# A change to a kernel

A Trainium2 kernel in raw Bass. Each change is traced through the code before it is run; then its result is given, and at the end why.

## The inputs

From the reference program:

~~~python
D_MODEL = 1024
BATCH = 1
SEQ = 256
DEPTH = 2
N_MIXERS = 2
SB_HEADS = 16
SB_HEAD_DIM = D_MODEL // SB_HEADS
Q_BLOCK = 128
D_RNN = (D_MODEL * 5) // 4
LRU_BLOCKS = 10
LRU_BLOCK_W = D_RNN // LRU_BLOCKS
CONV_W = 4
LRU_C = 8.0
D_FF = ((8 * D_MODEL // 3 + 127) // 128) * 128
N_SUB = 3
MACARON_W = 0.5
EPS = 1e-6
N_SB_LAYERS = (DEPTH + 1) // 2
N_LRU_LAYERS = DEPTH // 2
DEPTH_2 = 4
CHUNK = 64
N_MIXERS_2 = 3
MLA_HEADS = 16
QK_NOPE = 64
QK_ROPE = 32
V_HEAD = 64
Q_LORA = 384
KV_LORA = 256
ROPE_THETA = 10000.0
CONV_WIDTH = 31
POOL_WINDOWS = (2, 4, 8, 16)
POOL_GROUPS = len(POOL_WINDOWS)
D_FF_2 = 4 * D_MODEL
NORM_EPS = 1e-6
NEG_INF = -1e30
_first_inputs = second_inputs
_narrow_inputs = second_inputs
_drawn_inputs = setup_inputs
def setup_inputs(seed=0):
    out = dict(first_inputs(seed))
    for name, value in second_inputs(seed + 1).items():
        if name != "x":
            out[name + "_2"] = value
    return out
def setup_inputs(seed=0):
    import zlib
    import numpy as np
    out = dict(_drawn_inputs(seed))
    spreads = {}
    factors = {'lru_b_r': 4.537}
    for name, (base, spread) in spreads.items():
        noise = np.random.default_rng([zlib.crc32(name.encode()), seed]).standard_normal(out[name].shape)
        drawn = base * np.exp(spread * noise) if base else spread * noise
        out[name] = __import__('jax').numpy.asarray(drawn.astype(out[name].dtype))
    for name, factor in factors.items():
        out[name] = (out[name] * factor).astype(out[name].dtype)
    return out
~~~

## The kernel

This version passes the check below. Parts that the changes do not touch are left out, as marked.

~~~python
from contextlib import ExitStack
import numpy as np
import concourse.bass as bass
from concourse import mybir
F32 = mybir.dt.float32
F32R = mybir.dt.float32r
I32 = mybir.dt.int32
ALU = mybir.AluOpType
ACT = mybir.ActivationFunctionType
AX_X = mybir.AxisListType.X
P = 128
D = 1024
S = 256
KD = D // P
# ... lines 15 to 18 left out
HEADS, DH = 16, 64
NOPE, ROPE, VH = 64, 32, 64
QL, KVL = 384, 256
# ... lines 22 to 27 stand in the diff
MODC = 3 * D
CH = 2048
PC = CH // 2
RAWS = 4
# ... lines 32 to 34 left out
FIRSTS = 7
# ... lines 36 to 38 left out
    for name, count in shapes:
# ... lines 40 to 42 left out
class Counts:
    def __init__(self):
        self.n = {}
    def get(self, what):
        return self.n.get(what, 0)
    def add(self, what, by):
        self.n[what] = self.get(what) + by
    def next(self, what):
        self.add(what, 1)
        return self.get(what) - 1
# ... lines 53 to 56 left out
def tiles(pair, width=2):
# ... lines 58 to 61 left out
def build(nc, t, out, stop=None):
    ctx = ExitStack()
    def sb(name, shape, dt=F32):
        return ctx.enter_context(nc.sbuf_tensor(name, shape, dt))
    def sem(name):
        return ctx.enter_context(nc.semaphore(name))
    with ctx:
# ... lines 69 to 74 left out
        tmp = sb("tmp", [P, KD, S])
        a_hi = sb("a_hi", [P, KD, S], F32R)
        a_lo = sb("a_lo", [P, KD, S], F32R)
        sig = sb("sig", [P, 2, 2, S])
        ev = sb("ev", [P, 2, 2, S])
        ones = sb("ones", [P, P])
# ... lines 81 to 83 left out
        eps_col = sb("eps_col", [P, 1])
        lsp = sb("lsp", [P, 6, NB])
        rms = sb("rms", [P, 2, S])
        inv = sb("inv", [P, 2, S])
        rope = sb("rope", [P, S])
# ... lines 89 to 91 left out
        low = sb("low", [P, HEADS, 2])
        total = sb("total", [P, HEADS, 2])
        part = sb("part", [P, HEADS, 2])
# ... lines 95 to 105 left out
        ROW, NROW = param_rows(vec)
        vectors = {name: as_rows(t[name]) for name, _ in vec}
        for name, count in vec:
# ... lines 109 to 113 left out
        def col(name, i, n=1):
            return cols[:, ROW[name] + i:ROW[name] + i + n]
# ... lines 116 to 134 left out
        def two(buf, m):
            return buf[:, 2 * (m % 3):2 * (m % 3) + 2, :]
# ... lines 137 to 152 left out
        v = place([("ph", [P, KD, PP], F32), ("pa", [P, KD, PP], F32), ("pb", [P, KD, PP], F32), ("pp", [P, KD, S], F32)])
# ... lines 154 to 162 stand in the diff
        bk = ctx.enter_context(nc.psum_tensor("bk", [P, 8, 512], F32))
        landed = [sem(f"landed{i}") for i in range(RAWS)]
        hi_ready = sem("hi_ready")
        lo_ready = sem("lo_ready")
        piece_used = sem("piece_used")
        bank_free = [sem("bank_free0"), sem("bank_free1")]
# ... lines 169 to 174 left out
        sq_ready = sem("sq_ready")
        mean_done = sem("mean_done")
        rms_ready = sem("rms_ready")
# ... lines 178 to 198 left out
        ohi_ready = sem("ohi_ready")
# ... lines 200 to 221 left out
        rope_in = sem("rope_in")
# ... lines 223 to 240 stand in the diff
        pool_done = sem("pool_done")
# ... lines 242 to 253 left out
        dve_step = sem("dve_step")
        pool_step = sem("pool_step")
# ... lines 256 to 258 left out
        CHUNKS = {"ffn1": 34, "sb": 16, "lru": 16, "mla": 14, "ffn2": 32, "conv": 12, "pool": 1}
        WJOBS = {"ffn1": 13, "sb": 8, "lru": 7, "mla": 12, "ffn2": 10, "conv": 7, "pool": 2}
        PAIRS = {"ffn1": 11, "ffn2": 16}
        GROUPS = {"ffn1": 2, "sb": 1, "mla": 1, "ffn2": 1}
        stages, c, w, hid, grp = [], 0, 0, 0, 1
# ... lines 264 to 283 left out
        for st in stages:
# ... lines 285 to 288 left out
        def split(p):
            h = p % 2
            whole = [(lambda o: o, lambda r: r[:, h * PC:h * PC + PC])]
            st = [z for z in stages if 2 * z["c"] <= p][-1]
# ... lines 293 to 305 stand in the diff
                n, wide, at, cw = (2 - h) * 4, NOPE + ROPE, h * 8 * (NOPE + ROPE), P
                e = NOPE
# ... lines 308 to 313 left out
        def sq_pair(q):
            return (sig, ev)[q // 2][:, q % 2, :, :]
# ... lines 316 to 328 left out
        def is_free(eng, w, i=0):
            eng.wait_ge(bank_free[w % 2], w // 2 + 1 + i)
        def is_read(eng, w, i=0):
            eng.wait_ge(bank_free[w % 2], w // 2 + 2 + i)
        def is_done(eng, c, i=0):
            eng.wait_ge(piece_used, OPS + 2 * c + 8 * i)
        def job_banks(w, n=4, width=S):
            return bk[:, 4 * (w % 2):4 * (w % 2) + n, 0:width]
# ... lines 337 to 340 left out
        def _(sp):
# ... lines 342 to 347 left out
            def some(c, w, kt, n, col0, wide):
                chunk(c, w[kt * P:(kt + n) * P, col0:col0 + wide].rearrange("(k p) m -> p k m", p=P),
                      lambda r: r[:, 0:n * wide].rearrange("p (k m) -> p k m", m=wide))
# ... lines 351 to 368 left out
            for st in stages:
# ... lines 370 to 404 left out
                            plain(c + 16 + 8 * m + k, w2, 4 * k, 4, 512 * m)
# ... lines 406 to 418 stand in the diff
                    for b in range(8):
                        narrow(c + b, t["conv_w_pw1_2"][0], b // 2 * 256 + (1 - b % 2) * D)
                    for b in range(4):
                        plain(c + 8 + b, t["conv_w_pw2_2"][0], 4 * (b % 2), 4, 512 * (b // 2))
                elif st["kind"] == "pool":
                    sp.wait_ge(lo_ready, 2 * c + 2)
                    for kt in range(2):
                        sp.dma_start(raw[:, c % RAWS, kt * PC:(kt + 1) * PC].rearrange("p (g m) -> p g m", m=256),
                                     t["pool_w_2"][0].rearrange("g (k p) m -> k p g m", p=P)[kt])\
                            .then_inc(landed[c % RAWS] if kt else pool_landed, 16)
# ... lines 429 to 432 left out
        def _(pool):
# ... lines 434 to 448 left out
            def mod_next(g, r):
                if r < KD:
                    mod_load(g, r)
                elif g < LAST_GROUP:
                    mod_load(g + 1, 0)
# ... lines 454 to 492 left out
            pool.memset(rrow[:, 1, :], 1.0).then_inc(pool_step, 1)
            pool.wait_ge(pool_step, 2)
# ... lines 495 to 499 left out
            pool.affine_select(out=tri[:, :], in_=one1[:, :], compare_op=ALU.is_ge, fill=0.0, base=0,
# ... lines 501 to 518 stand in the diff
                if st["kind"] == "ffn2":
                    g, n = st["groups"], st["hid"]
# ... lines 521 to 528 left out
                    if g:
# ... lines 530 to 544 stand in the diff
                        if n - CONV_DVE >= DIAGS:
# ... lines 546 to 588 left out
        def _(act):
# ... lines 590 to 592 left out
            def pieces(a, b, i=0):
                for p in range(a, b):
                    c = p // 2
                    if p >= NPIECE or p - 1 in double:
                        continue
                    act.wait_ge(piece_used, p + 1 + 8 * i)
                    act.wait_ge(landed[c % RAWS], 16 * (c // RAWS + 1) + 16 * i)
                    if st_pool and p == 2 * st_pool[0]["c"]:
                        act.wait_ge(pool_landed, 16)
                    for o, r in split(p):
                        ins = act.activation(o(w_hi[:, p % OPS, :]), r(raw[:, c % RAWS, :]), ACT.Copy)
                    ins.then_inc(hi_ready, 2 if p in double else 1)
            def squares(src, dst, n):
                for q in range(0, n, 2):
                    b = min(q + 2, n)
                    act.activation(dst[:, q:b, :], src[:, q:b, :], ACT.Square).then_inc(sq_ready, b - q)
# ... lines 609 to 619 left out
            def root(w, scale=1.0):
                act.wait_ge(mean_done, k.next("mean") + 1)
                act.activation(rms[:, k.next("root") % 2, :], job_flat(w, S), ACT.Sqrt, bias=eps_col[:, 0:1], scale=scale).then_inc(rms_ready, 1)
# ... lines 623 to 639 left out
            def y_gated(g, w, f, scale=None, bias=None):
                act.activation(tmp[:, f, :], job_banks(w + f // 4)[:, f % 4, :], ACT.Identity, bias=0.0 if bias is None else bias(f),
                               scale=mv_g[:, g, f:f + 1] if scale is None else scale(f)).then_inc(yg_ready, 1)
# ... lines 643 to 651 left out
            def y_tail(g, w, c, b1=None, b2=None):
# ... lines 653 to 659 left out
                for f, sq in ((4, 1), (4, 0), (5, 1), (5, 0), (6, 1), (7, 1), (6, 0), (7, 0)):
                    if sq:
                        tile(f)
                        y_square(w, f, bias=b1)
                    else:
                        y_gated(g, w, f, bias=b2)
# ... lines 666 to 675 stand in the diff
            act.activation(cact[:, KD:2 * KD], col("c_2", 0, KD), ACT.Silu)
            act.activation(lsp[:, 0, :], col("lru_lambda", 0, NB), ACT.Abs).then_inc(cact_ready, 1)
            act.wait_ge(cact_ready, 1)
            act.activation(lsp[:, 1, :], lsp[:, 0, :], ACT.Exp, scale=-1.0).then_inc(cact_ready, 1)
            pieces(0, 2)
            for st in stages:
                p, c, w, g = 2 * st["c"], st["c"], st["w"], st["n"]
                if after(g) == "first":
# ... lines 684 to 687 left out
                    act.activation(rope[NOPE:P, :], rs[NOPE:P, 0, :], ACT.Sin).then_inc(rope_ready, 1)
# ... lines 689 to 702 left out
                if st["kind"] == "ffn2":
# ... lines 704 to 706 left out
                    with act.Fori(0, 4) as i:
                        for b in range(2):
# ... lines 709 to 711 left out
                            for e in range(2):
                                if e:
                                    is_read(act, w + b, i)
                                else:
                                    act.wait_ge(prod_ready, 8 * st["nth"] + 2 * i + b + 1)
# ... lines 717 to 719 left out
                    y_first(g, w + 8, c + 24)
# ... lines 721 to 766 stand in the diff
                            h = m - 2
# ... lines 768 to 776 stand in the diff
                    y_tail(g, w + 10, c + 14)
                elif st["kind"] == "conv":
                    with act.Fori(0, 2) as i:
                        for b in range(2):
                            pieces(p + 4 + 4 * b, p + 8 + 4 * b, i)
                            is_done(act, c + 1 + 2 * b, i)
                            for e in range(2):
                                ins = act.activation(sig[:, b, e, :], job_banks(w + b)[:, e, :], ACT.Sigmoid,
                                                     bias=cols[:, bass.ds(4 * i + ROW["conv_b_pw1_2"] + KD + 2 * b + e, 1)])
                            ins.then_inc(csig_ready, 1)
                    for n in range(CONV_DVE, KD):
                        act.wait_ge(dw_done, n - CONV_DVE + 1)
                        act.activation(cacc[:, n, :], job_banks(w + 4)[:, n - CONV_DVE, :], ACT.Identity,
                                       bias=col("conv_b_dw_2", n)).then_inc(conv_act, 1)
# ... lines 791 to 903 left out
        def _(pe):
# ... lines 905 to 918 left out
                def go(wh, wl, xh, xl, first, last):
                    for m in range(4):
                        o = job_banks(w)[:, m, :]
                        s = slice(P * m, P * m + P)
                        pe.matmul(o, wh[:, s], xh, start=first, stop=False)
                        pe.matmul(o, wh[:, s], xl, start=False, stop=False)
                        ins = pe.matmul(o, wl[:, s], xh, start=False, stop=last)
                    return ins
                return go
            def by_token(w):
                def go(wh, wl, xh, xl, first, last):
                    for b in range(2):
                        o = job_banks(w, 2, 512)[:, b, :]
                        s = slice(P * b, P * b + P)
                        pe.matmul(o, xh[:, s], wh, start=first, stop=False)
                        pe.matmul(o, xh[:, s], wl, start=False, stop=False)
                        ins = pe.matmul(o, xl[:, s], wh, start=False, stop=last)
                    return ins
# ... lines 937 to 989 left out
            def gate_up(c, w, i, second=None, act_from=None):
                is_free(pe, w, i)
                for q in range(4):
# ... lines 993 to 1004 left out
                    ins.then_inc(piece_used, 1)
                    if second is not None and q == 1:
                        second()
            def mean(w, src, n, ready=None):
                is_free(pe, w)
                for j in range(n):
                    if ready is not None:
                        ready(j)
                    else:
                        pe.wait_ge(sq_ready, k.next("sq") + 1)
                    ins = pe.matmul(job_flat(w, S), ones[:, :], src(j), start=(j == 0), stop=(j == n - 1))
                ins.then_inc(mean_done, 1)
# ... lines 1017 to 1028 stand in the diff
                    ins.then_inc(o_done, 1)
                if h == HEADS - 1:
                    k.add("oact", HEADS // 2)
# ... lines 1032 to 1063 left out
            for st in stages:
# ... lines 1065 to 1082 left out
                elif st["kind"] == "mla":
                    C = (lambda f: cn_hi[:, f, :], lambda f: cn_lo[:, f, :])
                    nc_ = 3 * st["nth"]
                    def by_columns(w, starts):
                        def go(p, r, f, xs, first, last):
                            wh, wl = (z[:, p % OPS, :] for z in (w_hi, w_lo))
                            xh, xl = (z(f) for z in xs)
                            for m, a in enumerate(starts(r)):
                                o = job_banks(w)[:, m, :]
                                pe.matmul(o, wh[:, a:a + P], xh, start=first, stop=False)
                                pe.matmul(o, wh[:, a:a + P], xl, start=False, stop=False)
# ... lines 1094 to 1100 stand in the diff
                            p = 2 * (c + 2 * n) + q
                            pe.wait_ge(lo_ready, 2 * RAWS + p + 1)
                            for r in range(2):
                                if n == 0:
# ... lines 1105 to 1130 stand in the diff
                            wh, wl = (z[:, (p + r) % OPS, :] for z in (w_hi, w_lo))
                            xh, xl = (z(3 + r) for z in C)
                            for m in range(4):
                                o, s = job_banks(j)[:, m, :], slice(P * m, P * m + P)
                                pe.matmul(o, wh[:, s], xh, start=(r == 0), stop=False)
                                pe.matmul(o, wh[:, s], xl, start=False, stop=False)
# ... lines 1137 to 1142 stand in the diff
                                xh, xl = (z(3 + r)[:, P * a:P * a + P] for z in C)
                                o = job_banks(j + 1, 2, 512)[:, a, :]
                                pe.matmul(o, xh, wh, start=(r == 0), stop=False)
# ... lines 1146 to 1167 stand in the diff
                            pe.wait_ge(pn_ready, m0 + h + 1)
                            if h >= 1:
# ... lines 1170 to 1182 stand in the diff
                elif st["kind"] == "conv":
# ... lines 1184 to 1297 left out
        def _(dve):
# ... lines 1299 to 1302 left out
            def own(ins):
                ins.then_inc(dve_step, 1)
                return k.next("step") + 1
            def own_wait(n):
                dve.wait_ge(dve_step, n)
            def pieces(a, b, i=0):
                for p in range(a, b):
                    c = p // 2
                    if p >= NPIECE or p - 1 in double:
                        continue
                    dve.wait_ge(hi_ready, p + 1 + 8 * i)
                    for o, r in split(p):
                        ins = dve.tensor_tensor(o(w_lo[:, p % OPS, :]), r(raw[:, c % RAWS, :]),
                                                o(w_hi[:, p % OPS, :].bitcast(F32)), ALU.subtract)
                    ins.then_inc(lo_ready, 2 if p in double else 1)
# ... lines 1318 to 1351 left out
            def inverse():
                s = k.get("rms") % 2
                dve.wait_ge(rms_ready, k.next("rms") + 1)
                own_wait(own(dve.reciprocal(inv[:, s, :], rms[:, s, :])))
                return inv[:, s, :]
# ... lines 1357 to 1384 left out
            def post(p):
                if p is not None:
                    pieces(p + 2, p + 3)
                iv = inverse()
                n = KD * k.next("posts")
                step = []
                for q in range(5):
                    if q < 4:
                        dve.wait_ge(yg_ready, n + 2 * q + 2)
                        step.append(own(dve.tensor_tensor(tmp[:, 2 * q:2 * q + 2, :], tmp[:, 2 * q:2 * q + 2, :],
                                                          iv.unsqueeze(1).to_broadcast([P, 2, S]), ALU.mult)))
                    if q:
# ... lines 1397 to 1407 stand in the diff
                    dve.wait_ge(h_ready, k.next("h") + 1)
                    dve.tensor_copy(a_hi[:, 2 * q:2 * q + 2, :], tmp[:, 2 * q:2 * q + 2, :]).then_inc(ln_hi, 1)
            def residual(w, c, m, g):
                for j in range(4):
# ... lines 1412 to 1416 left out
                    dve.scalar_tensor_tensor(out=x[:, f, :], in0=job_banks(w)[:, j, :],
                                             scalar=mv_g[:, g, f:f + 1], in1=x[:, f, :],
                                             op0=ALU.mult, op1=ALU.add).then_inc(x_ready, 1)
# ... lines 1420 to 1462 left out
            for st in stages:
# ... lines 1464 to 1473 left out
                if st["kind"] == "ffn2":
                    n = st["hid"]
                    def two_jobs(i):
                        for b in range(2):
# ... lines 1478 to 1480 left out
                            for e in range(2):
                                dve.wait_ge(sig_ready, n + 2 * b + e + 1 + 4 * i)
                                dve.wait_ge(hid_ready, n + 2 * b + e + 1 + 4 * i)
                                dve.tensor_tensor(ev[:, e, :, :], sig[:, e, :, :], sig[:, e, :, :], ALU.mult)\
                                    .then_inc(bank_free[(w + b) % 2] if e else prod_ready, 1)
# ... lines 1486 to 1488 left out
                    for u in range(8):
                        pieces(p + 36 + 4 * u, p + 39 + 4 * u - u // 7)
                        if st["groups"]:
                            mod_add(st["groups"][0], 4 + u // 2, u % 2)
                        if u < 7:
# ... lines 1494 to 1563 stand in the diff
                    dve.wait_ge(cu_zero, 1)
# ... lines 1565 to 1576 left out
                    step = {}
# ... lines 1578 to 1753 left out
~~~

## The check

Each version is built for the chip and then run in the instruction-level simulator with its race detector on. The run must end, and the outputs must be finite and agree with the reference within bounds. A version can fail by a data race, a semaphore race, a deadlock, NaN or inf, wrong values, a read of memory that it has not written, or a refusal by the build. The simulator fills memory that was never written with NaN and refuses most reads of bytes that still belong to an earlier tile. The race detector takes semaphore waits and drains, with what follows from them, as order. Queue order serves between TensorE's matmuls and transposes, except in the row-tile case below; on another engine it does not order a compute instruction's write after an earlier compute instruction's read, whatever the distance. It also counts as data races, when nothing orders them, two engines on one PSUM bank and 32-partition quadrant, reads included; two matmuls from different row tiles of one tiling mode into one bank and quadrant; and two Pool instructions in which different Q7 cores both read or both write the same 16 partitions, the cores being counted from each operand's start partition. A wait on an engine's compute instruction covers its earlier compute instructions. Most reads of SBUF or PSUM bytes last written under another tensor's name are refused, padding included.

## Change 1, to the kernel above

~~~diff
--- before.py
+++ after.py
@@ -22,6 +22,7 @@
 TAPS, WIDTH = 4, 31
 EPS = 1e-6
 NEG = -1e30
+HIDE = -2.0 ** 100
 WINDOWS = (2, 4, 8, 16)
 PADP = WINDOWS[-1]
 THETA = 10000.0
@@ -154,9 +155,9 @@
         ph, pa, pb, pp = (v[n] for n in ("ph", "pa", "pb", "pp"))
         v = place([("qf", [P, HEADS, S], F32), ("kf", [P, HEADS, S], F32), ("mvt", [P, 2, D], F32),
                    ("cn", [P, 5, S], F32), ("cn_hi", [P, 5, S], F32R), ("cn_lo", [P, 5, S], F32R),
-                   ("seen", [P, 384], F32)])
-        qf, kf, mvt, cn, cn_hi, cn_lo, seen = (
-            v[n] for n in ("qf", "kf", "mvt", "cn", "cn_hi", "cn_lo", "seen"))
+                   ("unseen", [1, 512], F32), ("unseen_r", [1, 512], F32R)])
+        qf, kf, mvt, cn, cn_hi, cn_lo, unseen, unseen_r = (
+            v[n] for n in ("qf", "kf", "mvt", "cn", "cn_hi", "cn_lo", "unseen", "unseen_r"))
         mp = place([("under_mp", [P, 2 * HEADS * S + 2 * D], F32), ("mp", [P, 6, 384], F32)])["mp"]
         mpt = tmp[:, 0:6, :].rearrange("p k s -> p (k s)").rearrange("p (n q) -> p n q", q=384)
         oout = place([("oout", [P, 2, D], F32)])["oout"]
@@ -223,18 +224,17 @@
         rope_arg = sem("rope_arg")
         rope_ready = sem("rope_ready")
         kv_done = sem("kv_done")
-        ckv_out = sem("ckv_out")
+        cq_out = sem("cq_out")
+        c_normed = sem("c_normed")
+        late_made = sem("late_made")
         nope_out = sem("nope_out")
         cnh_ready = sem("cnh_ready")
         cn_ready = sem("cn_ready")
         qf_ready = sem("qf_ready")
         kr_ready = sem("kr_ready")
-        seen_ready = sem("seen_ready")
         s_done = sem("s_done")
-        sm_ready = sem("sm_ready")
         low_ready = sem("low_ready")
         p_ready = sem("p_ready")
-        part_ready = sem("part_ready")
         pn_ready = sem("pn_ready")
         pt_done = sem("pt_done")
         pt_ready = sem("pt_ready")
@@ -293,13 +293,13 @@
             c = p // 2 - st["c"]
             if st["kind"] != "mla" or c >= 10:
                 return whole
-            if c >= 8:
+            if 4 <= c < 6:
                 return [(lambda o, e=e: o[:, 512 * e:512 * e + 512].rearrange("p (h x) -> p h x", x=NOPE),
                          lambda r, e=e: r[:, h * PC:h * PC + PC].rearrange("p (h x) -> p h x", x=NOPE + VH)
                          [:, :, NOPE * e:NOPE * e + NOPE]) for e in range(2)]
+            if 2 <= c < 4:
+                return [(lambda o: o[:, 0:2 * QL], lambda r: r[:, h * 2 * QL:(h + 1) * 2 * QL])]
             if c < 2:
-                return [(lambda o: o[:, 0:2 * QL], lambda r: r[:, h * 2 * QL:(h + 1) * 2 * QL])]
-            if c < 4:
                 n, wide, at, cw = 2, KVL + ROPE, h * 2 * (KVL + ROPE), KVL + 2 * ROPE
                 e = KVL
             else:
@@ -406,13 +406,13 @@
                 elif st["kind"] == "mla":
                     n = st["nth"]
                     for b in range(2):
-                        some(c + b, t["mla_w_dq_2"][n], 4 * b, 4, 0, QL)
+                        some(c + b, t["mla_w_dkv_2"][n], 4 * b, 4, 0, KVL + ROPE)
                     for b in range(2):
-                        some(c + 2 + b, t["mla_w_dkv_2"][n], 4 * b, 4, 0, KVL + ROPE)
+                        some(c + 2 + b, t["mla_w_dq_2"][n], 4 * b, 4, 0, QL)
+                    for b in range(2):
+                        some(c + 4 + b, t["mla_w_ukv_2"][n], 0, KVL // P, b * 1024, 1024)
                     for b in range(4):
-                        some(c + 4 + b, t["mla_w_uq_2"][n], 0, QL // P, b * 384, 384)
-                    for b in range(2):
-                        some(c + 8 + b, t["mla_w_ukv_2"][n], 0, KVL // P, b * 1024, 1024)
+                        some(c + 6 + b, t["mla_w_uq_2"][n], 0, QL // P, b * 384, 384)
                     for b in range(4):
                         plain(c + 10 + b, t["mla_w_o_2"][n], 4 * (b % 2), 4, 512 * (b // 2))
                 elif st["kind"] == "conv":
@@ -501,18 +501,6 @@
                                pattern=[[-1, P]], channel_multiplier=1).then_inc(consts, 1)
             if LAST_GROUP:
                 mod_load(1, 0)
-            def heads_low():
-                for m in range(HEADS // 2):
-                    if st["groups"] and m:
-                        mod_next(st["groups"][0], m)
-                    pool.wait_ge(part_ready, k.next("part") + 1)
-                    for e in range(2):
-                        for a in range(2):
-                            b = two(mp, m)[:, e, P * a:P + 2 * P * a]
-                            ins = pool.tensor_scalar(b, b, part[:, 2 * m + e, a:a + 1], None, ALU.mult)
-                    ins.then_inc(pn_ready, 1)
-                if st["groups"]:
-                    mod_next(st["groups"][0], KD)
             for st in stages:
                 if st["kind"] in ("mla", "conv", "pool", "lru"):
                     is_done(pool, st["c"])
@@ -530,15 +518,14 @@
                         for r in range(5, KD + 1):
                             mod_next(g[0], r)
                 elif st["kind"] == "mla":
-                    pool.memset(seen[:, :], 0.0).then_inc(pool_step, 1)
+                    pool.memset(unseen[:, :], 0.0).then_inc(pool_step, 1)
                     pool.wait_ge(pool_step, 3 + k.next("pstep"))
-                    pool.memset(seen[0:64, 64:P], NEG)
-                    pool.memset(seen[0:64, 320:384], NEG).then_inc(seen_ready, 1)
-                    for a, b in ((0, 2), (2, 3), (3, 5)):
-                        pool.wait_ge(cnh_ready, k.next("cn") + 1)
-                        pool.tensor_tensor(cn_lo[:, a:b, :], cn[:, a:b, :], cn_hi[:, a:b, :].bitcast(F32), ALU.subtract)\
-                            .then_inc(cn_ready, 1)
-                    heads_low()
+                    pool.memset(unseen[:, 0:64], 1.0)
+                    pool.memset(unseen[:, P + 64:2 * P], HIDE)
+                    pool.memset(unseen[:, P + 320:P + 384], HIDE).then_inc(late_made, 1)
+                    if st["groups"]:
+                        for r in range(1, KD + 1):
+                            mod_next(st["groups"][0], r)
                 elif st["kind"] == "conv":
                     pool.memset(cu[:, :, 0:WIDTH - 1], 0.0).then_inc(cu_zero, 1)
                     for n in range(CONV_DVE, KD):
@@ -666,10 +653,10 @@
                 root(w + 2)
                 act.wait_ge(yg_ready, KD * (nt + 1))
                 act.sem_inc(bank_free[(w + 1) % 2], 1)
-            def heads_out(n):
+            def heads_out(n, bank=4):
                 if n >= 0 and n % 2 == 0 and n // 2 < HEADS // 2:
                     act.wait_ge(o_done, k.next("o") + 1)
-                    act.activation(a_hi[:, n // 2, :], bk[:, 4 + n // 2 % 2, 0:S], ACT.Copy).then_inc(ohi_ready, 1)
+                    act.activation(a_hi[:, n // 2, :], bk[:, bank + n // 2 % 2, 0:S], ACT.Copy).then_inc(ohi_ready, 1)
             act.wait_ge(consts, 1)
             act.wait_ge(turn_read, 2)
             act.activation(cact[:, 0:KD], col("c", 0, KD), ACT.Silu)
@@ -721,46 +708,66 @@
                     pieces(p + 51, p + 67)
                     y_tail(g, w + 8, c + 32)
                 elif st["kind"] == "mla":
-                    pieces(p + 4, p + 8)
+                    nth = st["nth"]
+                    def c_high(a, b):
+                        act.wait_ge(c_normed, k.next("cn") + 1)
+                        act.activation(cn_hi[:, a:b, :], cn[:, a:b, :], ACT.Copy).then_inc(cnh_ready, 1)
+                    def c_root(bank, scale):
+                        act.wait_ge(mean_done, k.next("mean") + 1)
+                        act.activation(rms[:, k.next("root") % 2, :], bank, ACT.Sqrt, bias=eps_col[:, 0:1], scale=scale)\
+                            .then_inc(rms_ready, 1)
+                    pieces(p + 4, p + 6)
                     is_done(act, c + 2)
-                    act.activation(cn[:, 0:3, :], job_banks(w, 3), ACT.Copy).then_inc(bank_free[w % 2], 1)
-                    is_read(act, w)
-                    squares(cn[:, 0:2, :], sq_pair(0), 2)
-                    squares(cn[:, 2:3, :], sq_pair(1)[:, 0:1, :], 1)
-                    pieces(p + 8, p + 12)
+                    act.activation(sq_pair(0), job_banks(w, 2), ACT.Square).then_inc(sq_ready, 2)
+                    pieces(p + 6, p + 8)
+                    c_root(job_banks(w)[:, 3, :], D / KVL)
+                    pieces(p + 8, p + 10)
+                    c_high(3, 5)
+                    act.wait_ge(late_made, nth + 1)
+                    act.activation(unseen_r[:, :], unseen[:, :], ACT.Copy)
                     is_done(act, c + 4)
-                    act.activation(cn[:, 3:5, :], job_banks(w + 1, 2), ACT.Copy).then_inc(ckv_out, 1)
-                    act.wait_ge(ckv_out, st["nth"] + 1)
-                    squares(cn[:, 3:5, :], sq_pair(2), 2)
-                    root(w + 2, D / QL)
-                    root(w + 3, D / KVL)
-                    for b in range(4):
-                        pieces(p + 12 + 2 * b, p + 14 + 2 * b)
-                        is_done(act, c + 5 + b)
-                        act.activation(qf[0:NOPE, 4 * b:4 * b + 4, :], job_banks(w + 2 + b)[0:NOPE], ACT.Copy)\
-                            .then_inc(nope_out, 1)
+                    act.activation(sq_pair(1), job_banks(w + 1, 2), ACT.Square).then_inc(sq_ready, 2)
+                    act.activation(sq_pair(2)[:, 0, :], job_banks(w + 1)[:, 2, :], ACT.Square).then_inc(sq_ready, 1)
+                    act.activation(cn[:, 0:3, :], job_banks(w + 1, 3), ACT.Copy).then_inc(cq_out, 1)
+                    act.wait_ge(cq_out, nth + 1)
+                    act.sem_inc(bank_free[(w + 1) % 2], 1)
+                    pieces(p + 10, p + 12)
+                    c_root(job_banks(w + 1)[:, 3, :], D / QL)
                     for b in range(2):
-                        kv_job = w + 6 + 2 * b
-                        act.wait_ge(kv_done, 4 * st["nth"] + 2 * b + 1)
+                        kv_job = w + 2 + 2 * b
+                        act.wait_ge(kv_done, 4 * nth + 2 * b + 1)
                         for e in range(2):
                             ins = act.activation(kf[0:NOPE, 8 * b + e:8 * b + 8:2, :],
                                                  job_banks(kv_job)[NOPE * e:NOPE * e + NOPE], ACT.Copy)
                         ins.then_inc(bank_free[kv_job % 2], 1)
-                        act.wait_ge(kv_done, 4 * st["nth"] + 2 * b + 2)
+                        if b == 0:
+                            pieces(p + 12, p + 14)
+                        act.wait_ge(kv_done, 4 * nth + 2 * b + 2)
                         act.activation(mvt[:, :, 512 * b:512 * b + 512], job_banks(kv_job + 1, 2, 512), ACT.Copy)\
                             .then_inc(bank_free[(kv_job + 1) % 2], 1)
-                        pieces(p + 20 + 2 * b, p + 22 + 2 * b)
+                        if b == 0:
+                            c_high(0, 2)
+                            c_high(2, 3)
+                    pieces(p + 14, p + 16)
+                    for b in range(4):
+                        is_done(act, c + 7 + b)
+                        act.activation(qf[0:NOPE, 4 * b:4 * b + 4, :], job_banks(w + 6 + b)[0:NOPE], ACT.Copy)\
+                            .then_inc(nope_out, 1)
+                        pieces(p + 16 + 2 * b, p + 18 + 2 * b)
                     scale = (NOPE + ROPE) ** -0.5
                     o0 = k.get("o")
-                    act.wait_ge(qf_ready, 4 * st["nth"] + 4)
-                    m0 = HEADS // 2 * st["nth"]
+                    act.preload_act_table(ACT.Exp)
+                    m0 = HEADS // 2 * nth
                     for m in range(HEADS // 2 + 4):
                         if m < HEADS // 2:
                             act.wait_ge(low_ready, m0 + m + 1)
+                            if m >= 3:
+                                act.wait_ge(pt_done, m0 + m - 2)
                             for n in (2 * m, 2 * m + 1):
                                 for a in range(2):
-                                    s = two(mp, m)[:, n % 2, P * a:P + 2 * P * a]
-                                    ins = act.activation(s, s, ACT.Exp, bias=low[:, n, a:a + 1], scale=scale,
+                                    s = slice(P * a, P + 2 * P * a)
+                                    ins = act.activation(two(mp, m)[:, n % 2, s], bk[:, 2 * (m % 2) + n % 2, s], ACT.Exp,
+                                                         bias=low[:, n, a:a + 1], scale=scale,
                                                          accum_out=total[:, n, a:a + 1])
                             ins.then_inc(p_ready, 1)
                         if 2 <= m < HEADS // 2 + 2:
@@ -768,9 +775,9 @@
                             act.wait_ge(pt_done, m0 + h + 1)
                             if h >= 2:
                                 act.wait_ge(o_done, o0 + h - 1)
-                            act.activation(mpt[:, 2 * (h % 2):2 * (h % 2) + 2, :], bk[:, 2:4, 0:384], ACT.Copy)\
+                            act.activation(mpt[:, 2 * (h % 2):2 * (h % 2) + 2, :], bk[:, 4:6, 0:384], ACT.Copy)\
                                 .then_inc(pt_ready, 1)
-                        heads_out(2 * (m - 4))
+                        heads_out(2 * (m - 4), 6)
                     pieces(p + 24, p + 27)
                     y_first(g, w + 10, c + 12)
                     pieces(p + 27, p + 31)
@@ -1017,12 +1024,12 @@
                 k.add("root", 1)
             def y_mean(w):
                 mean(w, sq_of, KD)
-            def head_out(h, v, wt, ready):
+            def head_out(h, v, wt, ready, bank=4):
                 m, r = h // 2, slice(DH * (h % 2), DH * (h % 2) + DH)
                 pe.wait_ge(*ready)
                 if h % 2 == 0 and m >= 2:
                     pe.wait_ge(oact_ready, k.get("oact") + m - 1)
-                o = bk[r, 4 + m % 2, :]
+                o = bk[r, bank + m % 2, :]
                 pe.matmul(o[:, 0:S], v[:, 0, DH * h:DH * h + DH], wt[:, 0:S], start=True, stop=False)
                 ins = pe.matmul(o[:, P:S], v[:, 1, DH * h:DH * h + DH], wt[:, S:384], start=False, stop=True)
                 if h % 2:
@@ -1094,7 +1101,13 @@
                                 ins = pe.matmul(o, wl[:, a:a + P], xh, start=False, stop=last)
                             return ins
                         return go
-                    for n, (width, starts) in enumerate(((QL, (0, P, 2 * P)), (KVL + 2 * ROPE, (0, P, KVL - NOPE)))):
+                    nth = st["nth"]
+                    def c_mean(bank, src):
+                        for j, s in enumerate(src):
+                            pe.wait_ge(sq_ready, k.next("sq") + 1)
+                            ins = pe.matmul(bank, ones[:, :], s, start=(j == 0), stop=(j == len(src) - 1))
+                        ins.then_inc(mean_done, 1)
+                    for n, (width, starts) in enumerate(((KVL + 2 * ROPE, (0, P, KVL - NOPE)), (QL, (0, P, 2 * P)))):
                         is_free(pe, w + n)
                         go = by_columns(w + n, lambda r: [r * width + a for a in starts])
                         for q in range(4):
@@ -1105,26 +1118,13 @@
                                     pe.wait_ge(*act_in(2 * q + r))
                                 ins = go(p, r, 2 * q + r, A, q == 0 and r == 0, q == 3 and r == 1)
                             ins.then_inc(piece_used, 1)
+                            if n and q == 0:
+                                c_mean(job_banks(w)[:, 3, :], [sq_pair(0)[:, j, :] for j in range(2)])
                         turned()
-                    mean(w + 2, lambda j: sq_pair(j // 2)[:, j % 2, :], 3)
-                    mean(w + 3, lambda j: sq_pair(2)[:, j, :], 2)
-                    for b in range(4):
-                        is_free(pe, w + 2 + b)
-                        if b == 1:
-                            pe.wait_ge(rms_ready, k.get("root"))
-                        go = by_columns(w + 2 + b, lambda r: [r * 512 + P * m for m in range(4)])
-                        for q in range(2):
-                            p = 2 * (c + 4 + b) + q
-                            if b == 0:
-                                pe.wait_ge(cn_ready, nc_ + q + 1)
-                            pe.wait_ge(lo_ready, 2 * RAWS + p + 1)
-                            for r in range(2 - q):
-                                ins = go(p, r, 2 * q + r, C, q == 0 and r == 0, q == 1)
-                            ins.then_inc(piece_used, 1)
-                    pe.wait_ge(cn_ready, nc_ + 3)
+                    pe.wait_ge(cn_ready, nc_ + 1)
                     for b in range(2):
-                        p = 2 * (c + 8 + b)
-                        j = w + 6 + 2 * b
+                        p = 2 * (c + 4 + b)
+                        j = w + 2 + 2 * b
                         is_free(pe, j)
                         for r in range(2):
                             pe.wait_ge(lo_ready, 2 * RAWS + p + r + 1)
@@ -1137,6 +1137,8 @@
                                 ins = pe.matmul(o, wl[:, s], xh, start=False, stop=(r == 1))
                         ins.then_inc(kv_done, 1)
                         is_free(pe, j + 1)
+                        if b == 0:
+                            c_mean(job_banks(w + 1)[:, 3, :], [sq_pair(1 + j // 2)[:, j % 2, :] for j in range(3)])
                         for a in range(2):
                             for r in range(2):
                                 wh, wl = (z[:, (p + r) % OPS, 512:] for z in (w_hi, w_lo))
@@ -1146,22 +1148,35 @@
                                 pe.matmul(o, xh, wl, start=False, stop=False)
                                 ins = pe.matmul(o, xl, wh, start=False, stop=(r == 1))
                         ins.then_inc(kv_done, 1)
-                        pe.wait_ge(kv_done, 4 * st["nth"] + 2 * b + 2)
+                        pe.wait_ge(kv_done, 4 * nth + 2 * b + 2)
                         pe.sem_inc(piece_used, 2)
+                    for b in range(4):
+                        is_free(pe, w + 6 + b)
+                        go = by_columns(w + 6 + b, lambda r: [r * 512 + P * m for m in range(4)])
+                        for q in range(2):
+                            p = 2 * (c + 6 + b) + q
+                            if b == 0:
+                                pe.wait_ge(cn_ready, nc_ + q + 2)
+                            pe.wait_ge(lo_ready, 2 * RAWS + p + 1)
+                            for r in range(2 - q):
+                                ins = go(p, r, 2 * q + r, C, q == 0 and r == 0, q == 1)
+                            ins.then_inc(piece_used, 1)
                     for j in (w + 8, w + 9):
                         is_read(pe, j)
-                    pe.wait_ge(qf_ready, 4 * st["nth"] + 4)
-                    pe.wait_ge(kr_ready, st["nth"] + 1)
-                    m0 = HEADS // 2 * st["nth"]
+                    pe.wait_ge(qf_ready, 4 * nth + 4)
+                    pe.wait_ge(kr_ready, nth + 1)
+                    m0 = HEADS // 2 * nth
                     for m in range(HEADS // 2 + 3):
                         if m < HEADS // 2:
                             if m >= 2:
-                                pe.wait_ge(sm_ready, m0 + m - 1)
-                            r = slice(0, NOPE + ROPE)
+                                pe.wait_ge(p_ready, m0 + m - 1)
                             for e in range(2):
-                                n, o = 2 * m + e, bk[:, 6 * (m % 2) + e, :]
-                                pe.matmul(o[:, 0:P], qf[r, n, 0:P], kf[r, n, 0:P], start=True, stop=True)
-                                ins = pe.matmul(o[:, P:384], qf[r, n, P:S], kf[r, n, :], start=True, stop=True)
+                                n, o = 2 * m + e, bk[:, 2 * (m % 2) + e, 0:384]
+                                pe.matmul(o, unseen_r[:, 0:P], unseen_r[:, P:512], start=True, stop=True)
+                                pe.matmul(o[:, 0:P], qf[:, n, 0:P], kf[:, n, 0:P], start=False, stop=True,
+                                          skip_group_check=True)
+                                ins = pe.matmul(o[:, P:384], qf[:, n, P:S], kf[:, n, :], start=False, stop=True,
+                                                skip_group_check=True)
                             ins.then_inc(s_done, 1)
                         if 2 <= m < HEADS // 2 + 2:
                             h = m - 2
@@ -1170,13 +1185,13 @@
                                 pe.wait_ge(pt_ready, m0 + h)
                             for e in range(2):
                                 for a in range(3):
-                                    ins = pe.transpose(bk[:, 2 + e, P * a:P * a + P],
+                                    ins = pe.transpose(bk[:, 4 + e, P * a:P * a + P],
                                                        two(mp, h)[:, e, P * a:P * a + P], ident[:, :])
                             ins.then_inc(pt_done, 1)
                         if m >= 3:
                             h = m - 3
                             for e in range(2):
-                                head_out(2 * h + e, mvt, mpt[:, 2 * (h % 2) + e, :], (pt_ready, m0 + h + 1))
+                                head_out(2 * h + e, mvt, mpt[:, 2 * (h % 2) + e, :], (pt_ready, m0 + h + 1), 6)
                     pe.wait_ge(oact_ready, k.get("oact"))
                     job(c + 10, w + 10, 0, A, 0, KD, None)
                     job(c + 12, w + 11, 0, A, 0, KD, None, tail=w + 12)
@@ -1397,11 +1412,11 @@
                         r = slice(2 * q - 2, 2 * q)
                         own_wait(step[q - 1])
                         dve.tensor_tensor(x[:, r, :], x[:, r, :], tmp[:, r, :], ALU.add).then_inc(x_ready, 2)
-            def heads_out(n):
+            def heads_out(n, bank=4):
                 if n >= 0 and n % 2 == 0 and n // 2 < HEADS // 2:
                     m = n // 2
                     dve.wait_ge(ohi_ready, k.next("ohi") + 1)
-                    dve.tensor_tensor(a_lo[:, m, :], bk[:, 4 + m % 2, 0:S], a_hi[:, m, :].bitcast(F32),
+                    dve.tensor_tensor(a_lo[:, m, :], bk[:, bank + m % 2, 0:S], a_hi[:, m, :].bitcast(F32),
                                       ALU.subtract).then_inc(oact_ready, 1)
             def act_high():
                 for q in range(4):
@@ -1494,70 +1509,82 @@
                             pieces(p + 39 + 4 * u, p + 40 + 4 * u)
                     post(p + 64)
                 elif st["kind"] == "mla":
-                    pieces(p + 4, p + 12)
-                    def rotate(src, a, b, last):
-                        n = src.shape[1]
-                        tab = lambda r: rope[r, :].unsqueeze(1).to_broadcast([ROPE, n, S])
-                        C_, S_ = slice(NOPE, NOPE + ROPE), slice(NOPE + ROPE, P)
-                        own(dve.tensor_tensor(a, src[C_], tab(C_), ALU.mult))
-                        dve.tensor_tensor(b, src[S_], tab(S_), ALU.mult).then_inc(*last)
-                    dve.wait_ge(ckv_out, st["nth"] + 1)
+                    nth, grp = st["nth"], st["groups"]
+                    def unit(u):
+                        if grp:
+                            mod_add(grp[0], u // 2, u % 2)
+                    def c_norm(name, first, count, src, last=None):
+                        iv = inverse()
+                        for j in range(count):
+                            ins = dve.scalar_tensor_tensor(
+                                out=cn[:, first + j, :], in0=src(j), scalar=col(name, count * nth + j),
+                                in1=iv, op0=ALU.mult, op1=ALU.mult)
+                            if j % 2 or j == count - 1:
+                                ins.then_inc(c_normed, 1)
+                        if last is not None:
+                            dve.wait_ge(c_normed, k.get("cn") + 1)
+                            dve.sem_inc(*last)
+                    def c_low(a, b):
+                        dve.wait_ge(cnh_ready, k.next("cn") + 1)
+                        dve.tensor_tensor(cn_lo[:, a:b, :], cn[:, a:b, :], cn_hi[:, a:b, :].bitcast(F32), ALU.subtract)\
+                            .then_inc(cn_ready, 1)
+                    R, S_ = slice(NOPE, NOPE + ROPE), slice(NOPE + ROPE, P)
+                    pieces(p + 4, p + 6)
+                    is_done(dve, c + 2)
                     dve.wait_ge(rope_ready, 1)
-                    R = slice(NOPE, NOPE + ROPE)
-                    a, b_, kr = ev[R, 1, 0:1, :], ev[R, 1, 1:2, :], sig[R, 1, 1:2, :]
-                    rotate(job_banks(w + 1)[:, 2:3, :], a, b_, (bank_free[(w + 1) % 2], 1))
-                    own_wait(k.get("step"))
-                    is_read(dve, w + 1)
-                    own_wait(own(dve.tensor_tensor(kr, a, b_, ALU.add)))
-                    dve.tensor_copy(kf[R, :, :], kr.to_broadcast([ROPE, HEADS, S])).then_inc(kr_ready, 1)
-                    for a0, name, first, count in (("q", "mla_q_norm_g_2", 0, 3), ("kv", "mla_kv_norm_g_2", 3, 2)):
-                        iv = inverse()
-                        step = []
-                        for j in range(count):
-                            step.append(own(dve.scalar_tensor_tensor(
-                                out=cn[:, first + j, :], in0=cn[:, first + j, :], scalar=col(name, count * st["nth"] + j),
-                                in1=iv, op0=ALU.mult, op1=ALU.mult)))
-                        own_wait(step[-1])
-                        for j in range(0, count, 2):
-                            e = min(j + 2, count)
-                            dve.tensor_copy(cn_hi[:, first + j:first + e, :], cn[:, first + j:first + e, :])\
-                                .then_inc(cnh_ready, 1)
+                    a, b_, kr = ev[R, 1, 0, :], ev[R, 1, 1, :], sig[:, 1, 1:2, :]
+                    dve.tensor_tensor(a, job_banks(w)[R, 2, :], rope[R, :], ALU.mult)
+                    own_wait(own(dve.tensor_tensor(b_, job_banks(w)[S_, 2, :], rope[S_, :], ALU.mult)))
+                    dve.tensor_tensor(kr[R, 0, :], a, b_, ALU.add)
+                    kr_step = own(dve.tensor_tensor(kr[S_, 0, :], a, b_, ALU.add))
+                    pieces(p + 6, p + 8)
+                    c_norm("mla_kv_norm_g_2", 3, 2, lambda j: job_banks(w)[:, j, :], (bank_free[w % 2], 1))
+                    c_low(3, 5)
+                    own_wait(kr_step)
+                    dve.tensor_copy(kf[NOPE:P, :, :], kr[NOPE:P].to_broadcast([P - NOPE, HEADS, S])).then_inc(kr_ready, 1)
+                    pieces(p + 8, p + 10)
+                    unit(0)
+                    pieces(p + 10, p + 12)
+                    unit(1)
+                    dve.wait_ge(cq_out, nth + 1)
+                    c_norm("mla_q_norm_g_2", 0, 3, lambda j: cn[:, j, :])
+                    c_low(0, 2)
+                    c_low(2, 3)
+                    pieces(p + 12, p + 14)
+                    unit(2)
+                    pieces(p + 14, p + 16)
                     for b in range(4):
-                        pieces(p + 12 + 2 * b, p + 14 + 2 * b)
-                        dve.wait_ge(nope_out, 4 * st["nth"] + b + 1)
-                        if b:
-                            dve.wait_ge(qf_ready, 4 * st["nth"] + b)
-                        rotate(job_banks(w + 2 + b), tmp[R, 0:4, :], tmp[R, 4:8, :], (bank_free[(w + b) % 2], 1))
-                        own_wait(k.get("step"))
-                        is_read(dve, w + 2 + b)
-                        dve.tensor_tensor(qf[R, 4 * b:4 * b + 4, :], tmp[R, 0:4, :], tmp[R, 4:8, :], ALU.add)\
+                        unit(3 + b)
+                        dve.wait_ge(nope_out, 4 * nth + b + 1)
+                        dve.tensor_tensor(qf[NOPE:P, 4 * b:4 * b + 4, :], job_banks(w + 6 + b)[NOPE:P],
+                                          rope[NOPE:P, :].unsqueeze(1).to_broadcast([P - NOPE, 4, S]), ALU.mult)\
                             .then_inc(qf_ready, 1)
-                    pieces(p + 20, p + 24)
-                    dve.wait_ge(seen_ready, st["nth"] + 1)
-                    m0 = HEADS // 2 * st["nth"]
+                        dve.wait_ge(qf_ready, 4 * nth + b + 1)
+                        dve.sem_inc(bank_free[(w + b) % 2], 1)
+                        pieces(p + 16 + 2 * b, p + 18 + 2 * b)
+                    m0 = HEADS // 2 * nth
                     for m in range(HEADS // 2 + 4):
                         if m < HEADS // 2:
                             dve.wait_ge(s_done, m0 + m + 1)
-                            if m >= 3:
-                                dve.wait_ge(pt_done, m0 + m - 2)
-                            dve.tensor_tensor(two(mp, m), bk[:, 6 * (m % 2):6 * (m % 2) + 2, 0:384],
-                                              seen[:, :].unsqueeze(1).to_broadcast([P, 2, 384]), ALU.add)\
-                                .then_inc(sm_ready, 1)
-                            dve.wait_ge(sm_ready, m0 + m + 1)
                             for a in range(2):
                                 ins = dve.tensor_reduce(top[:, 2 * m:2 * m + 2, a:a + 1],
-                                                        two(mp, m)[:, :, P * a:P + 2 * P * a], AX_X, ALU.max)
+                                                        bk[:, 2 * (m % 2):2 * (m % 2) + 2, P * a:P + 2 * P * a], AX_X, ALU.max)
                             own_wait(own(ins))
                             dve.tensor_scalar(low[:, 2 * m:2 * m + 2, :], top[:, 2 * m:2 * m + 2, :],
                                               -(NOPE + ROPE) ** -0.5, None, ALU.mult).then_inc(low_ready, 1)
+                        heads_out(2 * (m - 4), 6)
                         if 1 <= m <= HEADS // 2:
-                            dve.wait_ge(p_ready, m0 + m)
-                            dve.reciprocal(part[:, 2 * m - 2:2 * m, :], total[:, 2 * m - 2:2 * m, :])\
-                                .then_inc(part_ready, 1)
-                            if st["groups"]:
-                                for h in range(2):
-                                    mod_add(st["groups"][0], m - 1, h)
-                        heads_out(2 * (m - 4))
+                            h = m - 1
+                            dve.wait_ge(p_ready, m0 + h + 1)
+                            own_wait(own(dve.reciprocal(part[:, 2 * h:2 * h + 2, :], total[:, 2 * h:2 * h + 2, :])))
+                            for e in range(2):
+                                for a in range(2):
+                                    s = two(mp, h)[:, e, P * a:P + 2 * P * a]
+                                    ins = dve.tensor_scalar(s, s, part[:, 2 * h + e, a:a + 1], None, ALU.mult)
+                            ins.then_inc(pn_ready, 1)
+                            unit(6 + m)
+                    if grp:
+                        unit(15)
                     pieces(p + 24, p + 30)
                     post(p + 28)
                 elif st["kind"] == "conv":
~~~

### Trace

1. Hunks in order.
   - `HIDE = -2.0 ** 100` is added.
   - `seen` [P,384] becomes `unseen` and `unseen_r`, each [1,512].
   - Semaphores `cq_out`, `c_normed` and `late_made` replace `ckv_out`, `seen_ready`, `sm_ready` and `part_ready`.
   - `split` and the DMA loads reorder the mla chunks to dkv, dq, ukv, uq.
   - Pool loses `heads_low`, the `cn_lo` subtraction and the `seen` fills, and gains the `unseen` fills.
   - ACT gets a new mla order: squares straight from PSUM, `c_high`, `c_root`, Exp read from PSUM.
   - PE gets `c_mean` into bank 3 of a job, the kv jobs before the uq jobs, a K=1 mask matmul, and scores in banks 0-3, transposes in 4-5, heads in 6-7.
   - DVE gets `c_norm`, `c_low`, `kr` on 64 rows, the q rope product, row maxima from PSUM and the normalisation.

2. Chunks. Chunks c+0,1 carry dkv, c+2,3 dq, c+4,5 ukv and c+6..9 uq. `split` tests `c < 2` for the KVL form, `2 <= c < 4` for QL, `4 <= c < 6` for ukv and the rest for uq. PE takes n=0 with width KVL+2*ROPE, n=1 with QL, kv pieces at `2 * (c + 4 + b)` and q pieces at `2 * (c + 6 + b)`. These agree.

3. Mask. `unseen[:, 0:64]` is 1. HIDE stands at 192..255 and 448..511, which is columns 64..127 and 320..383 of the moving slice `P:512`. The product puts HIDE on rows 0..63 in exactly the old `seen` columns. The start=True matmul writes 384 columns of the bank, and both score matmuls then accumulate with start=False. Pool writes, `late_made` orders the ACT copy to `unseen_r`, and PE reads that only after waits on later ACT work (`nope_out`, then `qf_ready`). The bits are set by the first matmul, so nothing stale is added.

4. Overlay. `under_mp` covers 2*16*256 + 2*1024 = 10240 words, so `mp` starts where `cn` does and ends 2304 words later. `unseen` starts 3840 words after `cn`, clear of `mp`. This matches the place of the old `seen`, with 640 more words.

5. Rope algebra. `qf[64:96]` holds q times the first table half and `qf[96:128]` the rotated q times the second; `kf[64:128]` holds `kr` twice. The K=128 dot product therefore equals the old sum. All 128 rows of both are written (0..63 by ACT, 64..127 by DVE) before `qf_ready` and `kr_ready` let PE read.

6. Half w of PSUM. PE writes dkv into banks 0..2 of the half and its mean into bank 3. ACT squares banks 0,1; DVE reads bank 2 for rope, and reads banks 0,1 only after `inverse()`, whose `rms_ready` follows the ACT squares. The DVE release of `bank_free[w % 2]` waits on `c_normed`, which covers its earlier reads. No bank is shared without order here.

7. Scratch. `sq_pair(q)` is `(sig, ev)[q // 2][:, q % 2, :, :]`, so pair 0 is `sig[:, 0]`, pair 1 is `sig[:, 1]` and pair 2 is `ev[:, 0]`. The new `kr` is `sig[:, 1, 1:2, :]`, the second plane of pair 1. The old code squared only `sq_pair(1)[:, 0:1, :]`, leaving that plane alone. The new ACT line `act.activation(sq_pair(1), job_banks(w + 1, 2), ACT.Square)` writes both planes, so partitions 64..127 of `sig[:, 1, 1, :]` are shared with `kr`. Is the last DVE read of `kr` ordered before that write?

8. DVE order: the `kr` writes, `pieces(p + 6, p + 8)`, `c_norm` for kv (increments `c_normed`), `c_low(3, 5)`, `own_wait(kr_step)`, then `dve.tensor_copy(kf[NOPE:P, :, :], kr[NOPE:P]...)`, which reads `kr` and increments `kr_ready`. The first signals after that read are `kr_ready` and the `lo_ready` increments for p+8 and p+9.

9. ACT order before the square: `c_root`, `pieces(p + 8, p + 10)`, `c_high(3, 5)` (waits `c_normed`), `late_made`, the `unseen_r` copy, `is_done(act, c + 4)`. The `c_normed` wait covers the `kr` writes, so write after write is ordered. It does not cover the copy, which DVE issues later, after `c_low` has taken `cnh_ready` from this same `c_high`.

10. Could `is_done(act, c + 4)` carry the order through PE? It asks for `piece_used` of pieces up to p+7. PE consumes those on `lo_ready` up to p+7, which DVE increments in `pieces(p + 6, p + 8)`, before `c_norm`. The n=1 loop also waits on `is_free(w+1)` and, in `c_mean`, on `sq_ready` from ACT; `cn_ready` and `kr_ready` are waited on only after it. Could the DMA carry it? `landed` for chunk c+4 concerns a raw slot whose earlier occupant is chunk c, consumed before all this. `late_made` comes from Pool, which in this stage waits before it only on the stage start and its own step. No path runs from the `kr` copy to the ACT square.

11. The DVE read of `kr` and the ACT write to the same bytes are thus a write after read on two engines with nothing between them. The Trainium skill states that engines are independent and synchronise only through semaphores. In a late schedule squares of cq would also reach `kf`, but the detector needs only the missing order.

12. Remaining places.
   - `ev[64:96, 1]` holds a and b_, while pair 2 is `ev[:, 0]`: disjoint.
   - In the head loop, PE reuses banks 0..3 after `p_ready` of pair m-2; that ACT instruction followed `low_ready`, so DVE's maxima are also covered.
   - ACT rewrites `two(mp, m)` after `pt_done` of pair m-3 (`m0 + m - 2`), matching three slots.
   - DVE's multiply follows `p_ready`, and PE transposes after `pn_ready`.
   - Loop waits: PE's cq mean sits after `is_free(j + 1)`, released by ACT after `cq_out`, and ACT has by then issued the squares, so no cycle appears.

13. Forecast. The `kr` plane reused by the widened square is unordered on every schedule, in each mla layer, and precedes the head loop. No certain earlier failure shows, and the step counts match. A data race on `sig[64:128, 1, 1, :]` is expected.

Verdict before the run: it fails with a data race (chance of passing: 6 in 100).

### Result

The version failed with a data race.

~~~text
RaceCondition: Single-core race (core 0)
WRITE(sig) without proper synchronization with prior op READ(sig) which is DVE instruction #931, but this WRITE is only synchronized with DVE instructions through #929.
Prior Instruction I-22951 : DVE TensorCopy wait:S[dve_step]>=102 out=[dt.float32@kf_80_set+262144:[[4096, 64], [1, 4096]]] in=[dt.float32@sig_set+66304:[[1024, 64], [0, 16], [1, 256]]]  update:S[kr_ready]++1
Current Instruction I-3774 : ACT Activation out=[dt.float32@sig_set+512:[[1024, 128], [1, 512]]] in=[dt.float32@bk_set:[[4096, 128], [512, 2], [1, 256]], 0, 1, 0] func=ActivationFunctionType.Square  update:S[sq_ready]+=2
~~~

## Trying a fix

Steps 7 to 11 found it: DVE #931, the TensorCopy that increments `kr_ready`, reads `sig` as `kr`; ACT's I-3774 Square over `sq_pair(1)` is synchronised with DVE only through #929. ACT must wait for that layer's `kr_ready`, keeping both the squares and the scratch plane in place.

~~~diff
--- before.py
+++ after.py
@@ -727,4 +727,5 @@
                     act.activation(unseen_r[:, :], unseen[:, :], ACT.Copy)
                     is_done(act, c + 4)
+                    act.wait_ge(kr_ready, nth + 1)
                     act.activation(sq_pair(1), job_banks(w + 1, 2), ACT.Square).then_inc(sq_ready, 2)
                     act.activation(sq_pair(2)[:, 0, :], job_banks(w + 1)[:, 2, :], ACT.Square).then_inc(sq_ready, 1)
~~~

The copy adds one to `kr_ready` per mla layer, so `nth + 1` names this layer's copy, and the square then follows it. No cycle arises: the copy needs only `cnh_ready` from `c_high(3, 5)`, which ACT issues earlier, and pieces already fed. No semaphore or space is added. The remaining risk is a second fault behind this one, such as the K=1 mask matmul beside K=128 scores, or a bound on values. Chance of passing: 80 in 100.

The patched version passed the check.

The run confirms that a wait on `kr_ready` before the second square closes the race; the patched version was not run on a chip. It cures the fault and gives up the overlap of the cq squares, and the ACT work behind them, with DVE's copy. The sentence given with the patch, "the copy needs only `cnh_ready`" and pieces already fed, is too narrow: before the copy DVE also waits on `rope_ready`, `rms_ready` and its own steps. Those close no cycle here.

## Why change 1 failed

The deciding rule is that engines are ordered only by semaphores, from the Trainium skill's architecture overview. The old kernel also kept `kr` in that plane, but squared only `sq_pair(1)[:, 0:1, :]`, so these squares never touched it. Without the wait a chip could let squares of cq reach `kf`; how often was not measured.

The trace in hindsight. The forecast was right, and by the real cause. Steps 7 to 11 decided it, and the message confirms them.

The patched version's pass settles, for the simulator, the doubts closed in steps 3 to 6 and 12: the mask matmul, the overlay, the rope algebra, the shared banks and the head loop. Step 10 rests in part on lines left out (the value of `OPS`, parts of the Pool program), and so do steps 2 and 4 (the rest of `split`, and `place`); the message confirms the missing order that step 10 concludes.

To carry over. When a change widens a write into shared scratch, list every value still held in the newly covered planes and find the semaphore that follows its last read; a wait that covers only the value's producer does not protect a later reader.
